# A change to a kernel

A Trainium2 kernel in raw Bass. Each change is traced through the code before it is run; then its result is given, and at the end why.

## The inputs

From the reference program:

~~~python
D_MODEL = 1024
BATCH = 1
SEQ = 256
DEPTH = 2
HEAD_DIM = 64
HEADS_PER_GROUP = 8
DILATION_GROUPS = ((128, 1), (512, 4), (2048, 16))
N_GROUPS = len(DILATION_GROUPS)
ATTN_WIDTH = N_GROUPS * HEADS_PER_GROUP * HEAD_DIM
ATTN_OUT_WIDTH = HEADS_PER_GROUP * HEAD_DIM
CONV_CH = D_MODEL
CONV_WIDTH = 31
D_FF = ((8 * D_MODEL // 3 + 255) // 256) * 256
IN_WIDTH = 3 * ATTN_WIDTH + 2 * CONV_CH + 2 * D_MODEL
ROPE_THETA = 10000.0
Q_BLOCK = 128
EPS = 1e-6
NEG = -1e30
MIX_WIDTH = D_MODEL
FOURIER_WIDTH = MIX_WIDTH // 2
N_HEADS = (MIX_WIDTH - FOURIER_WIDTH) // HEAD_DIM
N_KV_HEADS = 2
KV_GROUP = N_HEADS // N_KV_HEADS
WINDOW = 128
BLOCK = 128
D_FF_2 = 2816
CONV_WIDTH_2 = 3
Q_COLS = N_HEADS * HEAD_DIM
KV_COLS = N_KV_HEADS * HEAD_DIM
IN_COLS = FOURIER_WIDTH + Q_COLS + 2 * KV_COLS
_drawn_inputs = setup_inputs
def setup_inputs(seed=0):
    out = dict(first_inputs(seed))
    for name, value in second_inputs(seed + 1).items():
        if name != "x":
            out[name + "_2"] = value
    return out
def setup_inputs(seed=0):
    import zlib
    import numpy as np
    out = dict(_drawn_inputs(seed))
    spreads = {}
    factors = {'ffn1_norm': 3.976,
     'mix_norm': 4.738,
     'q_norm': 8.0,
     'k_norm': 8.0,
     'conv_ln_g': 3.813,
     'conv_ln_b': 3.227,
     'ffn2_norm': 4.735,
     'norm1_2': 3.7,
     'b_fourier_2': 3.787,
     'q_norm_2': 8.0,
     'k_norm_2': 8.0,
     'sink_2': 8.0,
     'g_fourier_out_2': 6.17,
     'g_attn_out_2': 5.374,
     'norm2_2': 5.554,
     'conv_b_2': 5.508}
    for name, (base, spread) in spreads.items():
        noise = np.random.default_rng([zlib.crc32(name.encode()), seed]).standard_normal(out[name].shape)
        drawn = base * np.exp(spread * noise) if base else spread * noise
        out[name] = __import__('jax').numpy.asarray(drawn.astype(out[name].dtype))
    for name, factor in factors.items():
        out[name] = (out[name] * factor).astype(out[name].dtype)
    return out
~~~

## The kernel

This version passes the check below. Parts that the changes do not touch are left out, as marked.

~~~python
import math
import numpy as np
import concourse.bass as bass
from concourse import mybir
F32 = mybir.dt.float32
F32R = mybir.dt.float32r
ALU = mybir.AluOpType
ACT = mybir.ActivationFunctionType
AX = mybir.AxisListType
P = 128
D = 1024
S = 256
KT = D // P
# ... lines 14 to 17 left out
HD = 64
HEADS = 8
GROUPS = 3
TAPS = 31
HALF = TAPS // 2
EPS = 1e-6
NEG = -1e30
TAPS_GLU, TAPS_QK, TAPS_V, TAPS_HEAD = 7, 6, 8, 16
SLOTS = 3
CW = 16 * P
UPW = 2 * HALF + S
OUT_BANKS = (6, 0, 1, 2)
OUT_BANKS2 = (0, 1, 2, 7)
QK_CHUNKS = 6
ROWS = 2 * QK_CHUNKS
# ... lines 33 to 35 left out
QK0 = GLU0 + 8
V0 = QK0 + 12
GATE0 = V0 + 2
# ... lines 39 to 52 left out
P1 = {}
P2 = {}
def _columns(table, spec):
    at = 0
# ... lines 57 to 60 left out
NP1 = _columns(P1, [("ffn1", 8), ("mix", 8), ("ffn2", 8), ("final", 8), ("glu_b", 16), ("qk_b", 24),
                    ("gate_b", 16), ("qk_g", 6), ("conv_w", 8 * TAPS), ("conv_b", 8), ("ln_g", 8),
# ... lines 63 to 65 left out
C = {}
NCONST = _columns(C, [("ident", P), ("ones", P), ("heads", P), ("rot", P), ("cos1", S), ("sin1", S),
                      ("cos2", S), ("sin2", S), ("eps", 1),
                      ("sums", 2 * HD - 2), ("mask1", 4 * S), ("mask2", 2 * S)])
# ... lines 70 to 73 left out
LN_BANK = 1
QK_ORDER = ((0, 0), (1, 0), (0, 2), (1, 2), (0, 4), (1, 4), (0, 1), (1, 1), (0, 3), (1, 3), (0, 5), (1, 5))
def qk_tile(i):
    of_k, c = QK_ORDER[i]
    return 2 * (QK_CHUNKS * of_k + c)
def qk_gain(i):
    of_k, c = QK_ORDER[i]
    return GROUPS * of_k + c // 2
# ... lines 82 to 88 stand in the diff
    return c in (B_K, B_V, B_SEQ, B_WO0 + 3, B_WO0 + 4)
class Count:
    def __init__(self, start):
        self.n = dict(start)
        self.loops = []
        self.followed = set()
    def at(self, name, ahead=0):
        v = self.n.get(name, 0) + ahead
        for reg, per in self.loops:
            if per.get(name, 0):
                v = reg * per[name] + v
        return v
    def up(self, name, k=1):
        self.n[name] = self.n.get(name, 0) + k
        self.followed.add(name)
# ... lines 104 to 106 left out
        before = dict(self.n), self.followed
# ... lines 108 to 110 left out
        before = dict(self.n), self.followed
# ... lines 112 to 116 left out
    def leave(self, before, times):
        _, per = self.loops.pop()
        before, outer = before
        wrong = {k: (self.n[k] - before.get(k, 0), per.get(k, 0)) for k in self.followed
                 if self.n[k] - before.get(k, 0) not in (0, per.get(k, 0))}
        assert not wrong, wrong
        self.followed = outer
        for k, v in per.items():
            self.n[k] = before.get(k, 0) + v * times
_FFN_LOOP = dict(hi=3, lo=3, pe=3, slot=3, load0=16, load1=16, load2=16, half=1, up=2, silu=2, prod=2,
                 hidhi=2, hid=2)
PER_FFN1 = dict(_FFN_LOOP)
PER_FFN2 = dict(_FFN_LOOP, tap0=2, conv3=2, link=2)
def _stream(chunks):
    return dict(hi=chunks, lo=chunks, pe=chunks, slot=chunks, load0=16 * chunks // 3,
                load1=16 * chunks // 3, load2=16 * chunks // 3)
def _ffns(n):
    return dict(half=n * (PAIRS - 1), up=n * JT, silu=n * JT, prod=n * JT, hidhi=n * JT, hid=n * JT,
# ... lines 135 to 141 stand in the diff
PER_LAYER2 = dict(
    _stream(CHUNKS2), **_ffns(1), x=8, sq=8, ssum=2, stat=2, std=2, h32=8, hhi=8, h=8, prm=1,
    z=3, zsq=3, qstat=2, qvar=2, qstd=2, qrstd=2, rot=3, rope=3, qbc=3, qk=3, v=1, s=4, nm=16, p=16, pn=8, pt=8, ptc=8,
    o=4, yc=4, asq=4, asum=1, astat=1, astd=1, uhi=2, uh=2, dft=1, ghi=4, g=4, seq=1, fhi=2, f=2, yf=2, fsum=1, fstat=1,
    fstd=1, mf=4, mixhi=4, mixh=4, wo=1, tap0=JT, conv3=JT, link=1 + 2 * 2 + 3 + 1 + 8 + 2 + 1 + 2 + 1 + 1 + JT)
# ... lines 147 to 153 stand in the diff
             "yf", "fsum", "fstat", "fstd", "mf", "wo")
def build(nc, d):
    sem = {n: nc.alloc_semaphore("s_" + n) for n in Semaphores.NAMES}
    load = [nc.alloc_semaphore(f"s_load{i}") for i in range(SLOTS)]
    state = {"at": -(-nc.sbuf_base // 64) * 64}
    def sb(name, shape, dt, at=None):
        size = int(np.prod(shape[1:])) * 4
        if at is None:
            at = state["at"]
            state["at"] += -(-size // 64) * 64
        return nc.alloc_sbuf_tensor_at(name, shape, dt, offset=at)
# ... lines 165 to 171 left out
    const = sb("const", [P, C["mask1"]], F32)
    eps = const[:, C["eps"]:C["eps"] + 1]
# ... lines 174 to 178 left out
    qk_bg = sb("qk_bg", [P, 4 * QK_CHUNKS], F32)
    gate_hb = sb("gate_hb", [P, 16], F32)
    std = sb("std", [P, 2, S], F32)
    rstd = sb("rstd", [P, 2, S], F32)
    small = sb("small", [P, 96], F32)
    at_a = state["at"]
    qk = sb("qk", [P, 24, S], F32)
# ... lines 186 to 195 left out
    at_u = state["at"]
    upad = sb("upad", [P, KT, UPW], F32)
    n_hi = sb("n_hi", [P, KT, S], F32R, at_u)
    n_lo = sb("n_lo", [P, KT, S], F32R, at_u + KT * S * 4)
    yt_hi = sb("yt_hi", [P, 4, S], F32R, at_u)
    yt_lo = sb("yt_lo", [P, 4, S], F32R, at_u + 4096)
    cv = sb("cv", [P, KT, S], F32)
    gate = sb("gate", [P, 16, S], F32)
    bv = sb("bv", [P, GROUPS * 512], F32, at_u + (KT * UPW + KT * S) * 4)
    spread = sb("spread", [P, 2 * ROWS * HD], F32, at_u + (KT * UPW + KT * S) * 4 + 10240)
    at_t = state["at"]
    z = sb("z", [P, 2, S], F32)
    zsq = sb("zsq", [P, 2, S], F32)
    state["at"] += 4096
# ... lines 210 to 218 stand in the diff
    pt_sb = sb("pt_sb", [P, 2, 4, P], F32, at_t + 4096)
    sgm = sb("sgm", [P, 2, S], F32, at_t)
    f_hi = sb("f_hi", [P, 4, S], F32R, at_a)
    f_lo = sb("f_lo", [P, 4, S], F32R, at_a + 4096)
    qk2 = sb("qk2", [P, 5, S], F32, at_a + 8192)
    v2 = sb("v2", [P, 2, P], F32, at_a + 13312)
    epsv = sb("epsv", [P, S], F32, at_a + 14336)
    pt2 = sb("pt2", [P, 2, 4, P], F32, at_a + 16384)
# ... lines 227 to 230 left out
    p2 = sb("p2", [P, 2, 2, 2, S + 4], F32, at_t + 2048)
    zsq2 = sb("zsq2", [P, 2, S], F32, at_t)
    ub = sb("ub", [P, 2, 2, S + 2], F32, at_a)
    c3 = sb("c3", [P, 2, 2, S], F32, at_a + 6144)
    g_hi = sb("g_hi", [P, 2, 2, 512], F32R, at_u)
    g_lo = sb("g_lo", [P, 2, 2, 512], F32R, at_u + 8192)
    yf = sb("yf", [P, 4, S], F32, at_u + 16384)
    ysq = sb("ysq", [P, 4, S], F32, at_u + 20480)
    spread2 = sb("spread2", [P, 2, 3 * P], F32, at_u + 24576)
    assert at_u + 28672 <= at_t
    psum = nc.alloc_psum_tensor("bank", [P, 8, 512], F32)
    bank = [psum[:, i, :] for i in range(8)]
    ident = const[:, C["ident"]:C["ident"] + P]
    ones = const[:, C["ones"]:C["ones"] + P]
    heads = const[:, C["heads"]:C["heads"] + P]
    rot = const[:, C["rot"]:C["rot"] + P]
    nmx, den, rden, _, nsink = (small[:, 16 * i:16 * i + 16] for i in range(5))
    def col(table, name, i=0):
        return prm[:, table[name] + i:table[name] + i + 1]
# ... lines 250 to 252 left out
        return t.rearrange("p (i e) -> p e i", e=2)
    def evens_first(t):
        return t.rearrange("p (e i) -> p e i", e=2)
    def sp_program(sp):
        cnt = Count({})
        def chunk(c, src, half):
            sp.wait_ge(sem["lo"], cnt.up("lo"))
            w = CW // 2 if half else CW
# ... lines 261 to 272 stand in the diff
                for k in range(3):
                    chunk(cb + k, stream[i * 3 + (layer * chunks + cb + k)], False)
                cnt.leave(before, PAIRS)
        def first_stream(stream):
            sp.wait_ge(sem["lo"], cnt.up("lo"))
            sp.dma_start(raw[:, 0, 0:CW // 2], stream[0][:, 0:CW // 2]).then_inc(sem["load0a"], 16)
            sp.dma_start(raw[:, 0, CW // 2:CW], stream[0][:, CW // 2:CW]).then_inc(load[0], 16)
            for k in range(1, 3):
                chunk(k, stream[k], False)
            with sp.Fori(0, PAIRS - 1) as i:
# ... lines 283 to 286 left out
        for l in range(L):
# ... lines 288 to 292 left out
            sp.dma_start(bv[:, :], d["bv"][l]).then_inc(sem["bv"], 16)
            if l == 0:
                sp.dma_start(mask_f[:, :, :].rearrange("p a b -> p (a b)"), d["const"][:, C["mask1"]:C["mask2"]])\
                    .then_inc(sem["mask1"], 16)
            sp.dma_start(spread[:, :], d["spread"]).then_inc(sem["bv"], 16)
            for c in range(VA0, FFN2_0):
                chunk(c, d["w1"][l * CHUNKS1 + c], half_chunk_1(c))
                i = c - QK0 - 5
                if 0 <= i < 2 * QK_CHUNKS:
                    turn_halves(i)
            ffn_stream(l, d["w1"], FFN2_0, CHUNKS1)
            cnt.end(layer, dict(lo=CHUNKS1, zg=2 * QK_CHUNKS, rope=2 * QK_CHUNKS))
        for l in range(L):
            layer = cnt.begin()
            chunk(0, d["w2"][l * CHUNKS2], half_chunk_2(0))
            if l == 0:
                sp.dma_start(mask2[:, :, :].rearrange("p a b -> p (a b)"), d["const"][:, C["mask2"]:NCONST])\
                    .then_inc(sem["mask2"], 16)
                halves = d["spread"].rearrange("p (j c) -> p j c", j=2)
                sp.dma_start(spread2[:, :, :], halves[:, :, 0:3 * P]).then_inc(sem["spread2"], 16)
# ... lines 313 to 318 left out
    def pe_program(pe):
        cnt = Count(dict(lo=SLOTS))
# ... lines 321 to 326 left out
        def take(name, k=1):
            pe.wait_ge(sem[name], cnt.up(name, k))
        def tile(part, c, i, n=P):
            return part[:, c % SLOTS, i * P:i * P + n]
        def gates_and_values(t):
            c, out = GATE0 + t, bank[GATE_BANKS[t % 2]]
            take("lo")
            late = late_spread_at(t)
# ... lines 335 to 341 stand in the diff
                               h_hi[:, k, :], h_lo[:, k, :], start=(k == 0 and j == 0))
            last.then_inc(sem["pe"], 1)
        def pairs(c, out, k0, nk, a_hi, a_lo, start, ready=None, stat_after=None, by_halves=False):
            if by_halves:
                pe.wait_ge(sem["lo0a"], 1)
            else:
                take("lo")
            for k in range(nk):
# ... lines 350 to 366 left out
        def spare_products(n):
            for _ in range(n):
                mm(bank[6][:, 0:S], ones, const[:, C["cos1"]:C["cos1"] + S], start=True, stop=True)
        def summed_stat():
            take("ssum")
            pe.wait_ge(sem["const"], 16)
# ... lines 373 to 376 left out
        def down(c, first=False):
            take("lo")
            for k in range(2):
# ... lines 380 to 382 left out
                last.then_inc(sem["half" if k == 0 else "pe"], 1)
# ... lines 384 to 422 left out
        def qk_tail1(i):
            if 1 <= i <= 2 * QK_CHUNKS:
                take("z")
                m = (i - 1) % QK_CHUNKS
                if i - 1 == QK_CHUNKS:
                    pe.wait_ge(sem["qstd"], cnt.at("qstd", 1))
                w = C["sums"] + HD - 2 - 2 * m
                for j in range(2):
                    last = mm(bank[7][j * HD:(j + 1) * HD, 0:S], const[:, w:w + HD], zgsq[:, j, :], start=(m == 0),
                              stop=(m == QK_CHUNKS - 1), skip_group_check=True)
                last.then_inc(sem["qstat"], 1)
            for c in spread_at(i):
                if c == 0:
                    take("qrstd")
                if c >= 2:
                    pe.wait_ge(sem["qk"], first["qk"] + c - 1)
                for j in range(2):
                    half = slice(j * HD, (j + 1) * HD)
                    at = j * ROWS * HD + c * P
                    last = mm(bank[3 + 2 * (c % 2) + j][:, 0:S], spread[half, at:at + P], rstd[half, 0, :],
                              start=True, stop=True)
                last.then_inc(sem["qbc"], 1)
        def late_spread(c):
            if c == QK_CHUNKS:
                take("qrstd")
            pe.wait_ge(sem["qk"], first["qk"] + c)
            for j in range(2):
                at = j * ROWS * HD + (c - QK_CHUNKS) * P
                last = mm(bank[LN_BANK][:, j * S:(j + 1) * S], spread[:, at:at + P], rstd[:, 1, :], start=True, stop=True)
            last.then_inc(sem["qbc"], 1)
        def score_pair(u):
# ... lines 454 to 457 left out
            for g in range(GROUPS):
                n = S if g == 0 else P
                cols = slice(0, S) if g == 0 else slice(qt * P, (qt + 1) * P)
                for e in range(2):
                    r = slice(e * HD, (e + 1) * HD)
                    last = mm(bank[3 + e][:, at:at + n], qk[r, 4 * g + hp, qt * P:(qt + 1) * P],
                              qk[r, 12 + 4 * g + hp, cols], start=(g == 0), stop=True, skip_group_check=True)
# ... lines 465 to 476 left out
        def value_pair(u):
# ... lines 478 to 481 left out
            for b, (g, kt) in enumerate(((0, 0), (0, 1), (1, qt), (2, qt))):
                for e in range(2):
                    v = g * 512 + (2 * hp + e) * HD
                    last = mm(bank[Y_BANK][e * HD:(e + 1) * HD, qt * P:(qt + 1) * P], v_sb[:, kt, v:v + HD],
# ... lines 486 to 505 left out
        def layer1(l):
            first["qk"] = cnt.at("qk")
# ... lines 508 to 522 left out
            pe.wait_ge(sem["bv"], cnt.up("bv", 32))
            for i in range(12):
                c = QK0 + i
# ... lines 526 to 530 left out
            for j in range(2):
                value_chunk(4 + j, V0 + j, h_hi, h_lo)
                qk_tail1(12 + j)
            pe.wait_ge(sem["qk"], first["qk"] + QK_CHUNKS)
            score_pair(0)
            for t in range(8):
                if t == 0:
                    take("v")
                if t >= 2:
                    pe.wait_ge(sem["gate"], cnt.at("gate", t - 1))
                gates_and_values(t)
                transpose_pair(t)
                if t == 3:
                    pe.wait_ge(sem["qk"], first["qk"] + 2 * QK_CHUNKS)
# ... lines 545 to 556 left out
            cnt.up("qk", 12)
# ... lines 558 to 563 left out
            take("gate", 8)
# ... lines 565 to 611 left out
        def head_stats(i):
            take("zsq")
            if i == 2:
                pe.wait_ge(sem["qvar"], cnt.at("qvar", 1))
            w = C["sums"] + HD - 2 - 2 * i
            for j in range(1 if i == 0 else 2):
                last = mm(bank[7][j * HD:(j + 1) * HD, 0:S], const[:, w:w + HD], zsq2[:, j, :],
                          start=(i != 1 or j == 1), stop=(i != 0), skip_group_check=True)
            if i:
                last.then_inc(sem["qstat"], 1)
        def turned(i):
            take("z")
            if i:
                pe.wait_ge(sem["rope"], first["rope"] + i)
            width = S if i == 0 else 2 * S
            at = 0 if i == 0 else 2 * i - 1
            mm(bank[6][:, 0:width], rot, zz[:, at:at + width // S, :], start=True, stop=True).then_inc(sem["rot"], 1)
        def head_norms(i):
# ... lines 630 to 634 left out
            last.then_inc(sem["qbc"], 1)
        def scores2(h):
            if h in (0, 2):
                pe.wait_ge(sem["qk"], first["qk"] + 2 + h // 2)
            if h:
                pe.wait_ge(sem["nm"], cnt.at("nm", 4 * h))
            for qt in range(2):
                for e in range(2):
                    r = slice(e * HD, (e + 1) * HD)
# ... lines 644 to 655 left out
        def values2(h):
            pe.wait_ge(sem["ptc"], cnt.at("ptc", 2 * h + 2))
            if h == 0:
                take("v")
                pe.wait_ge(sem["rope"], first["rope"] + 3)
            else:
                pe.wait_ge(sem["yc"], cnt.at("yc", h))
            for qt in range(2):
                for b in range(2):
                    for e in range(2):
                        last = mm(bank[6][e * HD:(e + 1) * HD, qt * P:(qt + 1) * P], v2[:, b, e * HD:(e + 1) * HD],
# ... lines 667 to 677 left out
        def layer2(l):
            first["qk"] = cnt.at("qk")
            first["rope"] = cnt.at("rope")
# ... lines 681 to 727 left out
            cnt.up("qk", 3)
            cnt.up("rope", 3)
            cnt.up("qvar", 2)
# ... lines 731 to 827 left out
    def act_program(act):
        cnt = Count(dict(pe=SLOTS))
        now = {"x": x, "wide": sq}
        fn = nc.scalar.activation
        def take(name, k=1):
            act.wait_ge(sem[name], cnt.up(name, k))
        def split(c, half=False):
            s = c % SLOTS
            w = CW // 2 if half else CW
            act.wait_ge(load[s], cnt.up(f"load{s}", 16))
            act.wait_ge(sem["pe"], cnt.up("slot"))
            fn(hi[:, s, 0:w], raw[:, s, 0:w], ACT.Copy).then_inc(sem["hi"], 1)
        def load_sqrt():
            act.wait_ge(sem["const"], 16)
            fn(small[:, 90:91], eps, ACT.Sqrt)
        def final_norm():
# ... lines 844 to 847 left out
            act.wait_ge(sem["const"], 16)
            take("stat")
            fn(std[:, 0, :], bank[7][:, 0:S], ACT.Sqrt, scale=1.0 / D, bias=eps).then_inc(sem["std"], 1)
# ... lines 851 to 859 left out
        def projection(c0, half):
            for m in range(KT):
                split(c0 + m + 2, half(c0 + m + 2))
# ... lines 863 to 866 left out
        def scaled_std():
            load_sqrt()
            take("stat")
            fn(std[:, 0, :], bank[7][:, 0:S], ACT.Sqrt, scale=1.0 / D, bias=eps).then_inc(sem["std"], 1)
# ... lines 871 to 881 left out
        def ffn1(cb):
# ... lines 883 to 891 left out
            with act.Fori(0, PAIRS - 2) as i:
# ... lines 893 to 897 left out
                take("half")
# ... lines 899 to 913 left out
            split(c + 5)
            cnt.up("half")
            cnt.up("pe", 4)
        def qk_step1(i):
            take("pe")
            if i < 2 * QK_CHUNKS:
                src = bank[(QK0 + i) % 3]
                if i >= 3:
# ... lines 922 to 928 stand in the diff
                take("qstat")
            if i in (QK_CHUNKS, 2 * QK_CHUNKS):
                fn(std[:, 0, :], bank[7][:, 0:S], ACT.Sqrt, scale=1.0 / HD, bias=eps).then_inc(sem["qstd"], 1)
            if i < 2 * QK_CHUNKS:
                for j in range(2):
                    last = fn(zgsq[:, j, :], src[:, j * S:(j + 1) * S], ACT.Square, bias=col(P1, "qk_b", qk_tile(i) + j))
                last.then_inc(sem["z"], 1)
        def exps_pair(u):
            for e in range(2):
                take("nm")
                i = 2 * u + e
                fn(p_sb[:, e, :], p_sb[:, e, :], ACT.Exp, scale=-1.0, bias=nmx[:, i:i + 1],
                   accum_out=den[:, i:i + 1]).then_inc(sem["p"], 1)
        def normed_pair(u):
            take("rd")
            for e in range(2):
                i = 2 * u + e
                fn(p_sb[:, e, :], p_sb[:, e, :], ACT.Copy, scale=rden[:, i:i + 1]).then_inc(sem["pn"], 1)
# ... lines 947 to 953 left out
        def first_high(half):
            cols = slice(half * CW // 2, (half + 1) * CW // 2)
            if half == 0:
# ... lines 957 to 959 left out
            fn(hi[:, 0, cols], raw[:, 0, cols], ACT.Copy).then_inc(sem["hi0a" if half == 0 else "hi"], 1)
# ... lines 961 to 972 left out
        def layer1(l):
# ... lines 974 to 988 left out
            fn(std[:, 0, :], bank[7][:, 0:S], ACT.Sqrt, scale=1.0 / D, bias=eps)
            fn(small[:, 92:94], bank[6][:, 0:2], ACT.Sqrt, scale=1.0 / D, bias=eps).then_inc(sem["std"], 1)
# ... lines 991 to 997 left out
            for t in range(8):
# ... lines 999 to 1001 left out
                if t >= 2:
                    act.wait_ge(sem["u"], cnt.at("u", t - 1))
                fn(sgm[:, t % 2, :], bank[c % 3][:, S:2 * S], ACT.Sigmoid, bias=col(P1, "glu_b", 8 + t))\
                    .then_inc(sem["sig"], 1)
            take("u", 8)
            take("bg")
            for i in range(2 * QK_CHUNKS + 2):
                split(QK0 + i + 2)
                qk_step1(i)
            take("rope", 3)
            take("v", 3)
            take("qk", QK_CHUNKS)
            cnt.up("qk", QK_CHUNKS)
            for t in range(8):
                exps_pair(t)
                normed_pair(t)
                split(GATE0 + t + 2, half_chunk_1(GATE0 + t + 2))
                if t:
                    take("o")
                    if t % 2 == 0:
                        y_copy(t // 2 - 1)
                take("pe")
                for j in range(2):
                    last = fn(gate[:, 2 * t + j, :], bank[GATE_BANKS[t % 2]][:, j * S:(j + 1) * S], ACT.Tanh, scale=0.5,
                              bias=gate_hb[:, 2 * t + j:2 * t + j + 1])
                last.then_inc(sem["gate"], 1)
# ... lines 1028 to 1039 left out
            fn(std[:, 0, :], bank[LN_BANK][:, 0:S], ACT.Sqrt, scale=1.0 / D, bias=eps).then_inc(sem["cstd"], 1)
            def norm_silu(p):
                take("cn")
                for j in range(2):
                    t = 2 * p + j
                    last = fn(cv[:, t, :], sq[:, t, :], ACT.Silu, scale=col(P1, "ln_g", t), bias=col(P1, "ln_b", t))
# ... lines 1046 to 1071 left out
        def tap0(u, at):
            take("up")
            for e in range(2):
                last = fn(c3[:, u, e, :], ub[:, u, e, 0:S], ACT.Identity, scale=at(4 * e), bias=at(4 * e + 3))
# ... lines 1076 to 1079 left out
        def ffn2(cb):
            split(cb + 2)
            scaled_std()
            tap0(0, lambda q: col(P2, "conv", q))
# ... lines 1084 to 1086 left out
            tap0(1, lambda q: col(P2, "conv", 8 + q))
            silu2(1)
            cnt.up("pe", 2)
            with act.Fori(0, PAIRS - 2) as i:
                before = cnt.enter(i, PER_FFN2)
                def at(u):
                    return lambda q: prm[:, bass.ds(i * 16 + (P2["conv"] + 16 + 8 * u + q), 1)]
# ... lines 1094 to 1100 left out
                take("half")
# ... lines 1102 to 1107 left out
            tap0(0, lambda q: col(P2, "conv", 16 * (PAIRS - 1) + q))
# ... lines 1109 to 1112 left out
            tap0(1, lambda q: col(P2, "conv", 16 * (PAIRS - 1) + 8 + q))
# ... lines 1114 to 1117 left out
            cnt.up("half")
# ... lines 1119 to 1121 left out
        def head_inputs(i):
            take("pe")
            nt, at = (1, 0) if i == 0 else (2, 2 * i - 1)
            src = two(bank[i])[:, 0:nt, :]
            fn(zsq2[:, 0:nt, :], src, ACT.Square).then_inc(sem["zsq"], 1)
            fn(zz[:, at:at + nt, :], src, ACT.Copy, scale=col(P2, "k_g" if i == 0 else "q_g")).then_inc(sem["z"], 1)
        def head_std(i):
            take("qvar")
            fn(std[:, i, :], std[:, i, :], ACT.Sqrt).then_inc(sem["qstd"], 1)
        def exps2(h):
            for i in range(4):
                take("nm")
                at = 4 * h + i
                src = p2[:, h % 2, i // 2, i % 2, 0:S + 1]
                fn(src, src, ACT.Exp, scale=-1.0, bias=nmx[:, at:at + 1], accum_out=den[:, at:at + 1]).then_inc(sem["p"], 1)
# ... lines 1137 to 1145 left out
        def dft_high(st, part):
            src = bank[st] if part == 0 else bank[(2, 7)[st]]
            fn(g_hi[:, st, part, :], src[:, :], ACT.Copy, scale=small[:, 94 + st:95 + st]).then_inc(sem["ghi"], 1)
        def mix_high(tiles, src):
            for b in range(2):
                take("mf")
                high_part(h_hi[:, tiles + 2 * b:tiles + 2 * b + 2, :], src[:, 2 * b:2 * b + 2, :], "mixhi")
        def layer2():
# ... lines 1154 to 1160 left out
            fn(small[:, 92:94], bank[4][:, 0:2], ACT.Sqrt, scale=1.0 / D, bias=eps).then_inc(sem["std"], 1)
# ... lines 1162 to 1209 left out
            fn(std[:, 0, :], bank[3][:, 0:S], ACT.Sqrt, scale=1.0 / 512, bias=eps).then_inc(sem["astd"], 1)
            mix_high(4, ya)
            take("pe")
            for b in range(2):
                for j in range(2):
                    m = 2 * b + j
                    last = fn(yf[:, m, :], bank[(2, 7)[b]][:, j * S:(j + 1) * S], ACT.Identity, bias=col(P2, "four_b", m))
# ... lines 1217 to 1219 left out
            fn(std[:, 1, :], bank[4][:, 0:S], ACT.Sqrt, scale=1.0 / 512, bias=eps).then_inc(sem["fstd"], 1)
# ... lines 1221 to 1232 left out
        act.dma_start(prm[:, 0:KT], d["prm"][:, P1["ffn1"]:P1["ffn1"] + KT]).then_inc(sem["gains"], 16)
# ... lines 1234 to 1236 left out
        act.dma_start(const[:, :], d["const"][:, 0:C["mask1"]]).then_inc(sem["const"], 16)
# ... lines 1238 to 1249 left out
    def dve_program(v):
        cnt = Count(dict(pe=SLOTS))
# ... lines 1252 to 1254 left out
        def take(name, k=1):
            v.wait_ge(sem[name], cnt.up(name, k))
        def pe_after(c):
            return start["pe"] + (c + 1)
        def link(ins):
            ins.then_inc(sem["link"], 1)
            v.wait_ge(sem["link"], cnt.up("link"))
        def split(c, half=False):
            s = c % SLOTS
            w = CW // 2 if half else CW
            take("hi")
            v.tensor_tensor(lo[:, s, 0:w], raw[:, s, 0:w], hi[:, s, 0:w].bitcast(F32), ALU.subtract)\
                .then_inc(sem["lo"], 1)
# ... lines 1268 to 1272 left out
        def final_norm(last_layer):
            cnt.up("sq", 4)
            take("std")
            link(v.reciprocal(rstd[:, 0, :], std[:, 0, :]))
            for p in range(4):
                for t in (2 * p, 2 * p + 1):
                    out, src, scale = x[:, t, :], x[:, t, :], rstd[:, 0, :]
                    if last_layer:
                        out, src, scale = natural(sq[:, t, :]), evens_first(src), evens_first(scale)
                    last = v.scalar_tensor_tensor(out, src, col(P1, "final", t), scale, ALU.mult, ALU.mult)
                last.then_inc(sem["x"], 1)
        def gain_of(table, gain, t):
# ... lines 1285 to 1287 left out
            return col(table, gain, t)
        def scale_x(p, table, gain):
            take("x")
            for j in range(2):
                t = 2 * p + j
                last = v.tensor_scalar(now["wide"][:, t, :], now["x"][:, t, :], gain_of(table, gain, t), None, ALU.mult)
# ... lines 1294 to 1297 left out
        def summed_squares():
            take("sq", 4)
            link(v.tensor_tensor(xsq[:, 0:4, :], xsq[:, 0:4, :], xsq[:, 4:8, :], ALU.add))
            link(v.tensor_tensor(xsq[:, 0:2, :], xsq[:, 0:2, :], xsq[:, 2:4, :], ALU.add))
            v.tensor_tensor(xsq[:, 0, :], xsq[:, 0, :], xsq[:, 1, :], ALU.add).then_inc(sem["ssum"], 1)
        def scaled_rstd():
            take("std")
            link(v.reciprocal(rstd[:, 0, :], std[:, 0, :]))
        def up(u, c, out):
            v.wait_ge(sem["pe"], c)
            v.tensor_tensor(out, two(bank[u][:, :]), rstd[:, 0, :].unsqueeze(1).broadcast_to([P, 2, S]), ALU.mult)\
                .then_inc(sem["up"], 1)
        def product(u, value_of):
            take("silu")
            v.tensor_tensor(prod_t[:, u, :], silu_t[:, u, :], value_of[:, u, 1, :], ALU.mult).then_inc(sem["prod"], 1)
# ... lines 1313 to 1318 left out
        def add_to_x(b, p, factor):
            part = now["x"][:, 2 * p:2 * p + 2, :]
            v.scalar_tensor_tensor(part, two(bank[b][:, :]), factor, part, ALU.mult, ALU.add).then_inc(sem["x"], 1)
# ... lines 1322 to 1345 left out
        def projection(c0, half, factor, table, gain):
            for m in range(KT):
                split(c0 + m + 2, half(c0 + m + 2))
# ... lines 1349 to 1355 left out
        def ffn1(cb, gain=None):
# ... lines 1357 to 1383 left out
            split(c + 3)
            last_hidden(0)
            up(1, pe_after(c + 1), up_t[:, 1, :, :])
            product(1, up_t)
            last_hidden(1)
            split(c + 4)
            if gain:
                scaled_residual(c + 3, 0.5, P1, gain)
# ... lines 1392 to 1403 stand in the diff
            v.wait_ge(sem["rope"], roped["rope"] + c + 1)
            t = qk[:, qk_tile(c):qk_tile(c) + 2, :]
            norm_of = two(bank[LN_BANK]) if late else psum[:, 3 + 2 * (c % 2):5 + 2 * (c % 2), 0:S]
            v.tensor_tensor(t, norm_of, t, ALU.mult).then_inc(sem["qk"], 1)
        def scaled_min(u):
            for e in range(2):
                take("s")
                i = 2 * u + e
                v.tensor_tensor_reduce(p_sb[:, e, :], bank[3 + e][:, :], mask_f[:, u % 2, :], -(HD ** -0.5), 3e38,
                                       ALU.add, ALU.min, nmx[:, i:i + 1]).then_inc(sem["nm"], 1)
        def inverse_sums(u):
            take("p", 2)
            v.reciprocal(rden[:, 2 * u:2 * u + 2], den[:, 2 * u:2 * u + 2]).then_inc(sem["rd"], 1)
        def conv_taps(u_done):
            for q in range(4):
                v.wait_ge(sem["u"], u_done + (2 * q + 2))
                before = [None, None]
                for k in range(TAPS):
                    for j in range(2):
                        t = 2 * q + j
                        src = upad[:, t, k:k + S]
                        w = col(P1, "conv_w", t * TAPS + k)
                        if k == 0:
                            ins = v.tensor_scalar(cv[:, t, :], src, w, col(P1, "conv_b", t), ALU.mult, ALU.add)
                        else:
                            v.wait_ge(sem["link"], before[j])
                            ins = v.scalar_tensor_tensor(cv[:, t, :], src, w, cv[:, t, :], ALU.mult, ALU.add)
                        if k < TAPS - 1:
                            ins.then_inc(sem["link"], 1)
                            before[j] = cnt.up("link")
# ... lines 1434 to 1436 left out
        def add_values(g, c, scale=None):
            v.wait_ge(sem["pe"], pe_after(c))
            for st in range(2):
                out, psum_v = v_sb[:, st, g * 512:(g + 1) * 512], bank[V_BANKS[g][st]][:, :]
                if scale is None:
                    last = v.tensor_tensor(out, psum_v, bv[:, g * 512:(g + 1) * 512], ALU.add)
                else:
                    last = v.scalar_tensor_tensor(out, psum_v, scale[:, st:st + 1], bv[:, g * 512:(g + 1) * 512],
                                                  ALU.mult, ALU.add)
            last.then_inc(sem["v"], 1)
        def first_low(half):
            cols = slice(half * CW // 2, (half + 1) * CW // 2)
            if half == 0:
# ... lines 1450 to 1452 left out
            v.tensor_tensor(lo[:, 0, cols], raw[:, 0, cols], hi[:, 0, cols].bitcast(F32), ALU.subtract)\
                .then_inc(sem["lo0a" if half == 0 else "lo"], 1)
        def first_inputs():
            def arrived(p):
                v.wait_ge(sem[f"xld{p}"], 16)
                v.sem_inc(sem["x"], 1)
                scale_x(p, P1, "ffn1")
# ... lines 1460 to 1475 left out
        def layer1(l):
# ... lines 1477 to 1479 left out
            else:
# ... lines 1481 to 1483 left out
                prepare(P1, "ffn1")
            roped["rope"] = cnt.at("rope")
# ... lines 1486 to 1489 left out
            take("std")
            link(v.reciprocal(small[:, 94:96], small[:, 92:94]))
            link(v.reciprocal(rstd[:, 0, :], std[:, 0, :]))
            split(VA0 + 4)
            take("bv", 32)
            add_values(0, VA0 + 1, small[:, 94:96])
            for p in range(4):
                n32 = sq[:, 2 * p:2 * p + 2, :]
                v.tensor_tensor(n32, n32, rstd[:, 0, :].unsqueeze(1).broadcast_to([P, 2, S]), ALU.mult)\
# ... lines 1499 to 1503 left out
            add_values(1, VA0 + 3, small[:, 94:96])
            v.memset(upad[:, :, 0:HALF], 0.0)
            v.memset(upad[:, :, HALF + S:UPW], 0.0)
# ... lines 1507 to 1509 left out
            def some_taps(n):
                for _ in range(n):
                    next(conv, None)
            for t in range(8):
                c = GLU0 + t
                split(c + 2)
                take("sig")
                v.scalar_tensor_tensor(natural(upad[:, t, HALF:HALF + S]), evens_first(bank[c % 3][:, 0:S]),
                                       col(P1, "glu_b", t), evens_first(sgm[:, t % 2, :]), ALU.add, ALU.mult)\
                    .then_inc(sem["u"], 1)
                if t == 1:
                    for g in range(2 * GROUPS):
                        b = P1["qk_b"] + 4 * g
                        v.tensor_scalar(qk_bg[:, 4 * g:4 * g + 4], prm[:, b:b + 4], col(P1, "qk_g", g), None, ALU.mult)
                    v.tensor_scalar(gate_hb[:, :], prm[:, P1["gate_b"]:P1["gate_b"] + 16], 0.5, None, ALU.mult)\
# ... lines 1525 to 1559 stand in the diff
                some_taps(TAPS_HEAD - 3 * len(late_spread_at(t)) if t < 6 else 8 * TAPS)
            split(GATE0 + 9, half_chunk_1(GATE0 + 9))
            take("mu")
            for t in range(KT):
                v.scalar_tensor_tensor(evens_first(sq[:, t, :]), natural(bank[LN_BANK][:, 0:S]), -1.0 / D,
                                       natural(cv[:, t, :]), ALU.mult, ALU.add).then_inc(sem["cc"], 1)
            for b in range(2):
                take("ythi")
                low_part(yt_lo[:, 2 * b:2 * b + 2, :], y_t[:, 2 * b:2 * b + 2, :], yt_hi[:, 2 * b:2 * b + 2, :], "yth")
            split(PROJ0 + 2, True)
            take("gate", 8)
            link(v.tensor_scalar(gate[:, 8:16, :], gate[:, 8:16, :], 1.0, None, ALU.add))
            take("cstd")
            link(v.reciprocal(rstd[:, 0, :], std[:, 0, :]))
            def normed(p):
                for j in range(2):
                    last = v.tensor_tensor(sq[:, 2 * p + j, :], sq[:, 2 * p + j, :], rstd[:, 0, :], ALU.mult)
# ... lines 1577 to 1594 left out
            for p in range(4):
# ... lines 1596 to 1601 left out
                v.scalar_tensor_tensor(t1[:, :, :], gate[:, 2 * p:2 * p + 2, :], 1.0, two(a[:, :]), ALU.add, ALU.mult)
                for j in range(2):
                    last = v.scalar_tensor_tensor(t2[:, j, :], b[:, j * S:(j + 1) * S], col(P1, "proj_b", 2 * p + j),
                                                  gate[:, 8 + 2 * p + j, :], ALU.add, ALU.mult)
                link(last)
                v.tensor_tensor(sq[:, 2 * p:2 * p + 2, :], t1[:, :, :], t2[:, :, :], ALU.add).then_inc(sem["mix"], 1)
            mix_low(3)
            projection(WOUT0, half_chunk_1, 0.5, P1, "ffn2")
# ... lines 1610 to 1612 left out
        def conv3(u, at):
            take("tap0")
            for e in range(2):
                last = v.scalar_tensor_tensor(c3[:, u, e, :], ub[:, u, e, 1:S + 1], at(4 * e + 1), c3[:, u, e, :],
                                              ALU.mult, ALU.add)
            link(last)
            for e in range(2):
                last = v.scalar_tensor_tensor(c3[:, u, e, :], ub[:, u, e, 2:S + 2], at(4 * e + 2), c3[:, u, e, :],
                                              ALU.mult, ALU.add)
            last.then_inc(sem["conv3"], 1)
        def ffn2(cb):
# ... lines 1624 to 1626 left out
            link(v.memset(ub[:, :, :, S + 1:S + 2], 0.0))
# ... lines 1628 to 1630 left out
            conv3(0, lambda q: col(P2, "conv", q))
# ... lines 1632 to 1634 left out
            conv3(1, lambda q: col(P2, "conv", 8 + q))
# ... lines 1636 to 1639 left out
                def at(u):
                    return lambda q: prm[:, bass.ds(i * 16 + (P2["conv"] + 16 + 8 * u + q), 1)]
# ... lines 1642 to 1657 left out
            conv3(0, lambda q: col(P2, "conv", 16 * (PAIRS - 1) + q))
# ... lines 1659 to 1662 left out
            conv3(1, lambda q: col(P2, "conv", 16 * (PAIRS - 1) + 8 + q))
# ... lines 1664 to 1673 left out
        def rope2(i):
            take("rot")
            nt, at = (1, 0) if i == 0 else (2, 2 * i - 1)
            c2, s2 = (const[:, C[n]:C[n] + S].unsqueeze(1).broadcast_to([P, nt, S]) for n in ("cos2", "sin2"))
            v.tensor_tensor(r1[:, 0:nt, :], zz[:, at:at + nt, :], c2, ALU.mult)
            link(v.tensor_tensor(r2[:, 0:nt, :], two(bank[6])[:, 0:nt, :], s2, ALU.mult))
            v.tensor_tensor(head_tiles(i), r1[:, 0:nt, :], r2[:, 0:nt, :], ALU.add).then_inc(sem["rope"], 1)
        def head_tiles(i):
            return qk2[:, 4:5, :] if i == 0 else qk2[:, 2 * i - 2:2 * i, :]
        def head_var(i):
            take("qstat")
            v.scalar_tensor_tensor(std[:, i, :], bank[7][:, 0:S], 1.0 / HD, epsv[:, :], ALU.mult, ALU.add)\
                .then_inc(sem["qvar"], 1)
        def head_rstd(i):
            take("qstd")
            v.reciprocal(rstd[:, i, :], std[:, i, :]).then_inc(sem["qrstd"], 1)
        def head_scale(i):
            take("qbc")
            v.wait_ge(sem["rope"], roped["rope"] + i + 1)
            t = head_tiles(i)
            v.tensor_tensor(t, two(bank[(5, 4, 7)[i]])[:, 0:1 if i == 0 else 2, :], t, ALU.mult).then_inc(sem["qk"], 1)
        def scaled_min2(h):
            take("s")
            for i in range(4):
# ... lines 1698 to 1701 left out
                v.tensor_tensor_reduce(p[:, 0:S], bank[3 + e][:, qt * S:(qt + 1) * S], mask2[:, qt, :], -(HD ** -0.5),
                                       nsink[:, head:head + 1], ALU.add, ALU.min, nmx[:, at:at + 1]).then_inc(sem["nm"], 1)
        def normed2(h, qt):
            take("p", 2)
            at = 4 * h + 2 * qt
            link(v.reciprocal(rden[:, at:at + 2], den[:, at:at + 2]))
            for e in range(2):
                p = p2[:, h % 2, qt, e, 0:S]
                last = v.tensor_scalar(p, p, rden[:, at + e:at + e + 1], None, ALU.mult)
            last.then_inc(sem["pn"], 1)
        def dft_low(st, part):
            take("ghi")
            src = bank[st] if part == 0 else bank[(2, 7)[st]]
            v.scalar_tensor_tensor(g_lo[:, st, part, :], src[:, :], small[:, 94 + st:95 + st],
                                   g_hi[:, st, part, :].bitcast(F32), ALU.mult, ALU.subtract).then_inc(sem["g"], 1)
        def summed_four(t, name):
            link(v.tensor_tensor(t[:, 0:2, :], t[:, 0:2, :], t[:, 2:4, :], ALU.add))
            v.tensor_tensor(t[:, 0, :], t[:, 0, :], t[:, 1, :], ALU.add).then_inc(sem[name], 1)
        def mix_half(i, src, gain, tiles):
            link(v.reciprocal(rstd[:, i, :], std[:, i, :]))
            for b in range(2):
                for t in (2 * b, 2 * b + 1):
                    last = v.scalar_tensor_tensor(src[:, t, :], src[:, t, :], col(P2, gain, t), rstd[:, i, :], ALU.mult, ALU.mult)
                last.then_inc(sem["mf"], 1)
            for b in range(2):
                take("mixhi")
                low_part(h_lo[:, tiles + 2 * b:tiles + 2 * b + 2, :], src[:, 2 * b:2 * b + 2, :],
# ... lines 1729 to 1732 left out
        def layer2(l):
            start["pe"] = cnt.at("pe")
            roped["rope"] = cnt.at("rope")
            v.tensor_copy(prm[:, 0:NP2], prm_all[:, L * NP1 + l * NP2:L * NP1 + (l + 1) * NP2]).then_inc(sem["prm"], 1)
            take("prm")
            link(v.tensor_scalar(nsink[:, 0:HEADS], prm[:, P2["sink"]:P2["sink"] + HEADS], -1.0, None, ALU.mult))
# ... lines 1739 to 1741 left out
            take("std")
            v.tensor_scalar(epsv[:, :], bank[3][:, 0:S], EPS / D, EPS * EPS, ALU.mult, ALU.add)
            link(v.reciprocal(small[:, 94:96], small[:, 92:94]))
# ... lines 1745 to 1753 left out
            for st in range(2):
                last = v.tensor_scalar(v2[:, st, :], bank[0][:, st * P:(st + 1) * P], small[:, 94 + st:95 + st], None, ALU.mult)
# ... lines 1756 to 1795 left out
            for b in range(2):
                take("yf")
                last = v.tensor_tensor(ysq[:, 2 * b:2 * b + 2, :], yf[:, 2 * b:2 * b + 2, :], yf[:, 2 * b:2 * b + 2, :], ALU.mult)
            link(last)
# ... lines 1800 to 1828 left out
    with nc.Block() as block:
        @block.sync
        def _(sp):
            sp_program(sp)
            sp.wait_ge(sem["x"], 4 + L * (PER_LAYER1["x"] + PER_LAYER2["x"]))
            sp.dma_start(d["out"], sq[:, :, :]).then_inc(sem["out"], 16)
            sp.wait_ge(sem["out"], 16)
# ... lines 1836 to 1865 left out
def _constants():
# ... lines 1867 to 1871 left out
    rot = np.zeros((P, P), np.float32)
# ... lines 1873 to 1878 left out
    cos, sin = np.cos(ang).T[i % (HD // 2)], np.sin(ang).T[i % (HD // 2)]
# ... lines 1880 to 1889 left out
        at = C["mask1"] + qt * 2 * S
        c[:, at:at + 2 * S] = np.where(np.concatenate(valid, axis=1), 0, NEG)
        q = (qt * P + i)[:, None]
        at = C["mask2"] + qt * S
# ... lines 1894 to 1897 left out
def _spread():
    half = np.zeros((HD, ROWS * HD), np.float32)
# ... lines 1900 to 1905 left out
def _layout(i):
    w1, bv, prm = [], [], []
# ... lines 1908 to 1967 left out
    return dict(x=x, w1=np.stack(w1), w2=np.stack(w2), bv=np.stack(bv), prm=np.concatenate(prm, axis=1),
                const=_constants(), spread=_spread())
# ... lines 1970 to 1980 left out
~~~

## The check

Each version is built for the chip and then run in the instruction-level simulator with its race detector on. The run must end, and the outputs must be finite and agree with the reference within bounds. A version can fail by a data race, a semaphore race, a deadlock, NaN or inf, wrong values, a read of memory that it has not written, or a refusal by the build. The simulator fills memory that was never written with NaN and refuses most reads of bytes that still belong to an earlier tile.

## Change 1, to the kernel above

~~~diff
--- before.py
+++ after.py
@@ -82,7 +82,7 @@
 def spread_at(i):
     return {8: [0], 9: [1], 10: [2], 11: [3], 12: [4], 13: [5]}.get(i, [])
 def late_spread_at(t):
-    return {0: [6, 7], 1: [8, 9], 2: [10], 3: [11]}.get(t, [])
+    return {0: [6], 1: [7, 8], 2: [9, 10], 3: [11]}.get(t, [])
 def half_chunk_1(c):
     return PROJ0 <= c < FFN2_0
 def half_chunk_2(c):
@@ -135,7 +135,7 @@
                 dpair=3 * n)
 PER_LAYER1 = dict(
     _stream(CHUNKS1), **_ffns(2), x=16, sq=16, stat=4, std=4, h32=16, hhi=16, h=16, prm=1,
-    bv=32, sig=8, u=8, z=12, qstat=12, qstd=2, qrstd=2, qbc=12, zg=12, turn0=6 * 64, turn1=6 * 64, rope=12, qk=12, bg=1, v=3, gate=8,
+    bv=32, sig=8, u=8, z=12, qstat=12, qstd=2, qrstd=2, qbc=12, zg=12, turn0=4 * 64, turn1=4 * 64, turn2=4 * 64, rope=12, qk=12, bg=1, v=3, gate=8,
     s=16, nm=16, p=16, rd=8, pn=16, pt=16, ptc=16, o=8, yc=4, ythi=2, yth=2,
     conv=8, mu=1, cc=8, csq=4, cvar=1, cstd=1, cn=4, cs=4, cshi=4, csh=4, mix=4, mixhi=4, mixh=4,
     ssum=3, link=2 * 3 + 1 + 2 * 2 + KT * (TAPS - 1) + 12 + 2 + 4)
@@ -147,7 +147,7 @@
 class Semaphores:
     NAMES = ("const", "prmld", "gains", "xld0", "xld1", "xld2", "xld3", "load0a", "hi0a", "lo0a", "bv", "mask1", "mask2",
              "spread2", "hi", "lo", "pe", "x", "sq", "stat", "std", "h32", "hhi", "h", "prm", "silu", "prod", "hidhi", "hid",
-             "half", "sig", "u", "z", "zg", "turn0", "turn1", "zsq", "qstat", "qvar", "qstd", "qrstd", "qbc", "bg", "rot",
+             "half", "sig", "u", "z", "zg", "turn0", "turn1", "turn2", "zsq", "qstat", "qvar", "qstd", "qrstd", "qbc", "bg", "rot",
              "rope", "qk", "v", "gate", "s", "nm", "p", "pt", "ptc", "o", "ythi", "yth", "conv", "mu", "cc", "csq", "cvar",
              "cstd", "cn", "cs", "cshi", "csh", "mix", "mixhi", "mixh", "link", "out", "up", "tap0", "dpair", "conv3",
              "uhi", "uh", "dft", "ghi", "g", "seq", "fhi", "f", "ssum", "rd", "pn", "yc", "asq", "asum", "astat", "astd",
@@ -210,9 +210,8 @@
     y_t = sb("y_t", [P, 4, S], F32, state["at"])
     t1 = sb("t1", [P, 2, S], F32)
     t2 = sb("t2", [P, 2, S], F32)
-    zg = sb("zg", [P, 3, 2, S], F32, at_t)
-    zgsq = sb("zgsq", [P, 2, S], F32, at_t + 6144)
-    zr = sb("zr", [P, 2, 2, S], F32, at_t + 8192)
+    zt = sb("zt", [P, 3, 2, 2, S], F32, at_t)
+    zgsq = sb("zgsq", [P, 2, S], F32, at_u + (KT * UPW + KT * S) * 4 + 6144)
     last_hi = sb("last_hi", [P, 2, S], F32R, at_t)
     last_lo = sb("last_lo", [P, 2, S], F32R, at_t + 2048)
     p_sb = sb("p_sb", [P, 2, 2 * S], F32, at_t)
@@ -261,12 +260,12 @@
             sp.dma_start(raw[:, c % SLOTS, 0:w], src[:, 0:w]).then_inc(load[c % SLOTS], 16)
         def turn_halves(i):
             sp.wait_ge(sem["zg"], cnt.up("zg"))
-            if i >= 2:
-                sp.wait_ge(sem["rope"], cnt.at("rope", i - 1))
+            if i >= 3:
+                sp.wait_ge(sem["rope"], cnt.at("rope", i - 2))
             for r in range(0, P, HD // 2):
                 f = r ^ (HD // 2)
-                sp.dma_start(zr[r:r + HD // 2, i % 2, :, :], zg[f:f + HD // 2, i % 3, :, :])\
-                    .then_inc(sem[f"turn{i % 2}"], 16)
+                sp.dma_start(zt[r:r + HD // 2, i % 3, 1, :, :], zt[f:f + HD // 2, i % 3, 0, :, :])\
+                    .then_inc(sem[f"turn{i % 3}"], 16)
         def ffn_stream(layer, stream, cb, chunks):
             with sp.Fori(0, PAIRS) as i:
                 before = cnt.enter(i, dict(lo=3))
@@ -335,7 +334,7 @@
             for k in range(KT):
                 if k == 2 and t:
                     value_pair(t - 1)
-                if k in (4, 7) and late:
+                if late and (k == 7 or (k == 4 and t)):
                     late_spread(late.pop(0))
                 for j in range(2):
                     last = mm3(out[:, j * S:(j + 1) * S], tile(hi, c, 2 * k + j), tile(lo, c, 2 * k + j),
@@ -922,7 +921,7 @@
                     take("rope")
                 for j in range(2):
                     t = qk_tile(i) + j
-                    last = fn(zg[:, i % 3, j, :], src[:, j * S:(j + 1) * S], ACT.Identity, scale=col(P1, "qk_g", qk_gain(i)),
+                    last = fn(zt[:, i % 3, 0, j, :], src[:, j * S:(j + 1) * S], ACT.Identity, scale=col(P1, "qk_g", qk_gain(i)),
                               bias=qk_bg[:, t:t + 1])
                 last.then_inc(sem["zg"], 1)
             if 1 <= i <= 2 * QK_CHUNKS:
@@ -1392,12 +1391,12 @@
             else:
                 residual(c + 3, 0.5)
             split(c + 5)
-        def rope1(i, cos, sin):
-            take(f"turn{i % 2}", 64)
-            v.tensor_tensor(zg[:, i % 3, :, :], zg[:, i % 3, :, :], cos, ALU.mult)
-            link(v.tensor_tensor(zr[:, i % 2, :, :], zr[:, i % 2, :, :], sin, ALU.mult))
+        def rope1(i, turns):
+            take(f"turn{i % 3}", 64)
+            both = zt[:, i % 3, :, :, :]
+            link(v.tensor_tensor(both, both, turns, ALU.mult))
             t = qk_tile(i)
-            v.tensor_tensor(qk[:, t:t + 2, :], zg[:, i % 3, :, :], zr[:, i % 2, :, :], ALU.add)\
+            v.tensor_tensor(qk[:, t:t + 2, :], zt[:, i % 3, 0, :, :], zt[:, i % 3, 1, :, :], ALU.add)\
                 .then_inc(sem["rope"], 1)
         def qk_scale(c, late=False):
             take("qbc")
@@ -1525,35 +1524,40 @@
                         .then_inc(sem["bg"], 1)
                 if t >= 2:
                     some_taps(TAPS_GLU)
-            c1, s1 = const[:, C["cos1"]:C["cos1"] + S], const[:, C["sin1"]:C["sin1"] + S]
-            c1, s1 = (t.unsqueeze(1).broadcast_to([P, 2, S]) for t in (c1, s1))
-            def qk_at(i):
-                if 2 <= i < 2 * QK_CHUNKS + 2:
-                    rope1(i - 2, c1, s1)
-                if i in (QK_CHUNKS + 1, 2 * QK_CHUNKS + 1):
-                    take("qstd")
-                    v.reciprocal(rstd[:, i // (2 * QK_CHUNKS), :], std[:, 0, :]).then_inc(sem["qrstd"], 1)
+            turns = const[:, C["cos1"]:C["cos1"] + 2 * S].rearrange("p (h s) -> p h s", h=2)
+            turns = turns.unsqueeze(2).broadcast_to([P, 2, 2, S])
+            def key_rstd(batch):
+                take("qstd")
+                v.reciprocal(rstd[:, batch, :], std[:, 0, :]).then_inc(sem["qrstd"], 1)
+            for i in range(12):
+                split(QK0 + i + 2)
+                if i >= 2:
+                    rope1(i - 2, turns)
+                if i == QK_CHUNKS + 1:
+                    key_rstd(0)
                 for c in spread_at(i - 1):
                     qk_scale(c)
-            for i in range(12):
-                split(QK0 + i + 2)
-                qk_at(i)
                 some_taps(TAPS_QK)
-            for j in range(2):
-                split(V0 + j + 2)
-                qk_at(12 + j)
-                some_taps(TAPS_V)
-            for c in spread_at(13):
+            split(V0 + 2)
+            rope1(10, turns)
+            for c in spread_at(11):
                 qk_scale(c)
-            add_values(2, V0 + 1)
+            some_taps(TAPS_V)
+            split(V0 + 3)
+            for c in spread_at(12) + spread_at(13):
+                qk_scale(c)
+            rope1(11, turns)
             v.wait_ge(sem["mask1"], 16)
             for t in range(8):
                 scaled_min(t)
+                if t == 0:
+                    key_rstd(1)
                 if t:
                     split(GATE0 + t + 1, half_chunk_1(GATE0 + t + 1))
-                else:
-                    some_taps(3)
                 inverse_sums(t)
+                if t == 0:
+                    add_values(2, V0 + 1)
+                    some_taps(TAPS_V)
                 for c in late_spread_at(t):
                     some_taps(3)
                     qk_scale(c, True)
~~~

### Trace

1. Hunks in diff order.
- `late_spread_at`: t=0 issues [6], t=1 [7, 8], t=2 [9, 10], t=3 [11].
- `PER_LAYER1`: turn0 and turn1 become 4*64, and turn2=4*64 is added. NAMES gains "turn2".
- `zg` and `zr` merge into `zt` [P,3,2,2,S] at at_t. `zgsq` moves into the gate area at +6144.
- `turn_halves`: three slots, semaphore `turn{i%3}`, rope wait from i=3.
- PE `gates_and_values`: k==4 late spread only when t is nonzero.
- ACT `qk_step1`: writes `zt[:, i%3, 0, j, :]`.
- DVE `rope1`: one multiply over both halves, then an add.
- DVE layer1: QK loop rewritten. `key_rstd(1)` and `add_values(2, V0 + 1)` move into the t=0 trip of the attention loop, and `some_taps` calls move.

2. Space. z and zsq take 2048 bytes each and 4096 is added, so y_t starts at at_t+8192, and t1 with t2 reach at_t+12288. `zt` is 3*2*2*256*4 = 12288 bytes, exactly at_t to at_t+12288. Old zr ended at 8192+4096 = 12288, so the extent is unchanged.

3. `zgsq` at its new place: does it hit bv or spread? The gate base is at_u+(8*286+8*256)*4. bv is 3*512*4 = 6144 bytes, so 0..6144. zgsq is 6144..8192. spread starts at 10240 and has 2*12*64*4 = 6144 bytes, ending at 16384. These are disjoint. Gate tile t writes 2048t..2048t+2048, so t=3 covers zgsq; that comes after ACT's `take("qstat")` for every chunk, so PE has read it. Gate tile t=2 covers 4096..6144, which is bv group 2, the operand of `add_values(2, ...)`. The order between those two rests on the "v" semaphore, followed in step 7.

4. Turns. Turn i=0 goes out behind chunk QK0+5, which needs split(QK0+2), made in DVE trip i=0. A middle turn, i=6, waits rope >= base+4, so `rope1(3)`, the last user of slot 0, is done. Turn 11 waits base+9, so `rope1(8)`, slot 2, is done. Each slot semaphore gets 4 DMAs * 16 per turn = 64 and four turns per layer; the DVE takes 64 each time. Turn i+3 on the same semaphore is issued only after `rope1(i)` took its 64, so no increments mix. ACT's write of slot i%3 for i>=3 takes rope i-2, which is again `rope1(i-3)`. Its write follows the turn's read, since rope1 waited for that DMA's full count.

5. `rope1` operands. `both` is [P,2,2,S] and `turns` is [P,2,2,S] with a zero step in the tile dimension; cos1 and sin1 are adjacent in `_columns`, so half 0 gets cos and half 1 gets sin. Both are SBUF, with three free dimensions. In-place multiply is element on element, and `link` orders it before the add. Link count stays 12.

6. The QK phase on the DVE. Trips i=9, 10, 11 scale c=0, 1, 2; after split(V0+2) comes c=3; after split(V0+3) come c=4 and 5. Does PE wait on something later? `qk_tail1(13)` issues c=5 after qk >= first+4, which c=0..3 supply. `qk_tail1(12)` needs the 12th z, from ACT `qk_step1(11)`, which takes rope 9 from `rope1(8)` at trip 10. Turn 10 needs split(V0) (trip 10) and turn 11 split(V0+1) (trip 11), both before the rope1 calls. PE then waits qk >= first+6, satisfied, and runs `score_pair(0)`. This phase completes.

7. Entry to the attention loop. ACT, after its 14 `qk_step1` trips, executes:
`take("rope", 3)`, `take("v", 3)`, `take("qk", QK_CHUNKS)`, then `for t in range(8): exps_pair(t)`.
The rope total is nine in trips 3..11 plus three, or 12; `rope1(11)` precedes the loop on the DVE, so that wait passes. What supplies "v"? `add_values` increments it once per call, and layer 1 calls it for g=0, 1, 2; PER_LAYER1 has v=3. For l=0 ACT therefore waits v >= 3, the third being `add_values(2, V0 + 1)`.

8. The DVE side at t=0 now runs:
`scaled_min(0)`; `key_rstd(1)`; `inverse_sums(0)`; then `add_values(2, V0 + 1)`.
`scaled_min(0)` takes two s from PE's `score_pair(0)` and raises nm to 2. `key_rstd(1)` takes qstd 2, written by ACT `qk_step1(12)`, which lies before `take("v", 3)`, so it passes. `inverse_sums(0)` does `take("p", 2)`. Who raises p? Only `exps_pair(0)` on ACT in layer 1, and that instruction stands behind `take("v", 3)`. v is 2, from groups 0 and 1. The third increment stands behind the p wait in DVE program order. Each engine has one instruction stream, as the Trainium skill's architecture overview states, and a wait stalls what follows it there.

9. Can another increment open the cycle? The layer-2 v inc comes later. `exps_pair` itself takes nm, not the cause. The removed line `add_values(2, V0 + 1)` before `v.wait_ge(sem["mask1"], 16)` supplied the third v before any p wait; nothing printed replaces it. ACT's printed lines between the qk loop and `exps_pair` are contiguous and not in the diff. The cycle holds on every schedule: ACT waits v from DVE, DVE waits p from ACT.

10. Late spreads. Chunk 6 at t=0 needs `qrstd` from `key_rstd(1)`, which runs before the stuck wait. `qk_scale(6)` follows `add_values` and is never reached. The counts 1, 2, 2, 1 sum to six, so no mismatch there.

11. Ranking: buffers, turn slots and the QK phase trace clean. The moved `add_values(2)` closes a two-engine cycle in layer 1, first loop, at t=0, certain and before any output. The forecast is a deadlock with ACT at v >= 3 and DVE at p >= 2.

Verdict before the run: it deadlocks (chance of passing: 3 in 100).

### Result

The version deadlocked.

~~~text
DeadlockException: Deadlock detected!
simulate(): machine quiescent with 17 timeline(s) still parked — deadlock:
  core 0 I-11275: parked on SemWait { wait: SyncWait { sync_type: semaphore, id: 147, ant_name: Some("s_v"), wait_mode: sem_ge_imm, wait_value: Some(3), wait_reg: None }, receive_overhead_ns: 4 }
  core 0 I-13673: parked on SemWait { wait: SyncWait { sync_type: semaphore, id: 151, ant_name: Some("s_p"), wait_mode: sem_ge_imm, wait_value: Some(2), wait_reg: None }, receive_overhead_ns: 7 }
  core 0 I-16277: parked on SemWait { wait: SyncWait { sync_type: semaphore, id: 96, ant_name: Some("barrier_Pool_Activation_PE_DVE_SP_gather"), wait_mode: sem_ge_imm, wait_value: Some(4), wait_reg: None }, receive_overhead_ns: 8 }
[cut]
~~~

## Trying a fix

Step 8 found it: I-11275 is ACT at s_v >= 3, I-13673 is DVE at s_p >= 2; the list is cut. ACT needs that v only before gate overwrites bv, so its wait moves behind the first exps_pair and normed_pair, keeping the moved add_values.

~~~diff
--- before.py
+++ after.py
@@ -1009,5 +1009,4 @@
                 qk_step1(i)
             take("rope", 3)
-            take("v", 3)
             take("qk", QK_CHUNKS)
             cnt.up("qk", QK_CHUNKS)
@@ -1015,4 +1014,6 @@
                 exps_pair(t)
                 normed_pair(t)
+                if t == 0:
+                    take("v", 3)
                 split(GATE0 + t + 2, half_chunk_1(GATE0 + t + 2))
                 if t:
~~~

ACT can raise p to 2 and take rd before it waits for v, so add_values(2, V0 + 1) is reached. The v count stays 3, and every gate write still follows the bv reads. The exps touch only p_sb and small, guarded by nm. The remaining risk is in left-out lines: the value banks now live longer beside the scores, and PE's v wait before gates_and_values(0) must cover the third increment. That risk looks modest. Chance of passing: 85 in 100.

The patched version passed the check.

The pass confirms that the parked waits are gone and that no second fault fails the check; the patched version was not run on a chip. The patch cures the fault, keeps the moved `add_values` and changes no count. The cause's "ACT needs that v only before gate overwrites bv" is false: at t=2 ACT's `nm` wait on `scaled_min(2)` already gives that order. The kept wait still holds `split(GATE0 + 2)` behind `add_values(2, V0 + 1)`.

## Why change 1 failed

In the kernel before the change, ACT's `take("v", 3)` was harmless because `add_values(2, V0 + 1)` preceded every p wait in layer 1 on the DVE.

The deciding rule is in the code, with the Trainium skill's statement that each engine has its own instruction stream and synchronizes through semaphores: a wait must not stand before an increment that its supplier has to see before it can supply. A chip would hang on the same waits (not run).

The trace in hindsight. The forecast was right, and steps 7 and 8 decided it. Recounted: 9 + 3 = 12 rope takes on ACT; late spreads 1 + 2 + 2 + 1 = 6; turns 4 × 64 per semaphore; `zt` 12288 bytes.

Step 3 says that the order between gate tile 2 and the bv read of `add_values(2, ...)` rests on the "v" semaphore, followed in step 7. The v wait gives that order, but the order does not rest on it alone: `scaled_min(2)`, which the DVE issues after `add_values(2, V0 + 1)`, raises the `nm` that ACT takes before gate tile 2, and step 7 only counts v. In the patched version the v wait gives the order a second time.

The trace named no second fault, and the pass shows none. The count at PE's `take("v")` at t == 0 depends on left-out lines, and the cut message does not show whether PE parked there too.

To carry over. When a call that increments a semaphore is moved behind a wait on its engine, find each engine that waits for that increment and check that it does not first have to pass that wait to supply, itself or through another engine, what the moved call now waits for.
